# A change to a kernel

A Trainium2 kernel in raw Bass. Each change is traced through the code before it is run; then its result is given, and at the end why.

## The inputs

From the reference program:

~~~python
D_MODEL = 1024
BATCH = 1
SEQ = 512
DEPTH = 1
HEAD_DIM = 64
RET_HEADS = 8
DSA_HEADS = 8
RET_WIDTH = RET_HEADS * HEAD_DIM
DSA_WIDTH = DSA_HEADS * HEAD_DIM
MIX_WIDTH = RET_WIDTH + DSA_WIDTH
IDX_HEADS = 8
IDX_DIM = 64
TOPK_MAX = 256
RET_CHUNK = 128
Q_BLOCK = 128
D_FF = 2816
CONV_WIDTH = 3
ROPE_THETA = 10000.0
EPS = 1e-6
IN_SIZES = (RET_WIDTH, RET_WIDTH, RET_WIDTH, RET_WIDTH,
            DSA_WIDTH, HEAD_DIM, HEAD_DIM,
            IDX_HEADS * IDX_DIM, IDX_DIM, IDX_HEADS)
IN_WIDTH = 4 * RET_WIDTH + DSA_WIDTH + 2 * HEAD_DIM + IDX_HEADS * IDX_DIM + IDX_DIM + IDX_HEADS
DEPTH_2 = 2
N_A_LAYERS = DEPTH_2 // 2
N_B_LAYERS = DEPTH_2 - N_A_LAYERS
HGRN_EXPAND = 128
HGRN_HEADS = D_MODEL // HGRN_EXPAND
HGRN_DK = HGRN_EXPAND
HGRN_DV = D_MODEL // HGRN_HEADS
HGRN_D_KEY = HGRN_HEADS * HGRN_DK
HGRN_D_VAL = HGRN_HEADS * HGRN_DV
HGRN_CHUNK = 64
NSA_HEADS = 16
NSA_KV_HEADS = 4
NSA_GROUP = NSA_HEADS // NSA_KV_HEADS
N_BRANCH = 3
CMP_BLOCK = 32
def setup_inputs(seed=0):
    out = dict(first_inputs(seed))
    for name, value in second_inputs(seed + 1).items():
        if name != "x":
            out[name + "_2"] = value
    return out
def setup_inputs(seed=0):
    import zlib
    import numpy as np
    out = dict(_drawn_inputs(seed))
    spreads = {}
    factors = {'mix_norm_post': 3.308,
     'ffn_norm_pre': 3.174,
     'ffn_norm_post': 4.669,
     'conv_b': 6.691,
     'ada_b_2': 3.399,
     'norm_mix_2': 8.0,
     'norm_ffn_2': 8.0,
     'hgrn_out_norm_2': 8.0,
     'kv_ada_b_2': 8.0,
     'kv_norm_2': 27.059,
     'nsa_k_norm_2': 25.988,
     'cmp_pos_2': 30.129,
     'nsa_q_norm_2': 27.963}
    for name, (base, spread) in spreads.items():
        noise = np.random.default_rng([zlib.crc32(name.encode()), seed]).standard_normal(out[name].shape)
        drawn = base * np.exp(spread * noise) if base else spread * noise
        out[name] = __import__('jax').numpy.asarray(drawn.astype(out[name].dtype))
    for name, factor in factors.items():
        out[name] = (out[name] * factor).astype(out[name].dtype)
    return out
~~~

## The kernel

This version passes the check below. Parts that the changes do not touch are left out, as marked.

~~~python
from contextlib import ExitStack
import numpy as np
import concourse.bass as bass
from concourse import mybir
F32 = mybir.dt.float32
F32R = mybir.dt.float32r
I8 = mybir.dt.int8
ALU = mybir.AluOpType
ACT = mybir.ActivationFunctionType
AX = mybir.AxisListType.X
P = 128
S = 512
NT = S // P
D = 1024
KT = D // P
# ... lines 16 to 18 left out
DFF = 2816
FT = DFF // P
# ... lines 21 to 36 left out
VEC_ROWS = [("mix_norm_pre", 8), ("ffn_norm_pre", 8), ("norm_mix_2", 16), ("norm_ffn_2", 16), ("kv_norm_2", 8), ("c_2", 8)]
# ... lines 38 to 64 left out
def build(nc, io, out):
    ctx = ExitStack()
    with ctx:
# ... lines 68 to 76 left out
        x_hi = over("x_hi", [P, KT, S], 0)
        x_lo = over("x_lo", [P, KT, S], KT * S + 19456)
# ... lines 79 to 95 left out
        vec = sb("vec", [P, 416])
# ... lines 97 to 109 left out
        ident = small[:, 0:128]
# ... lines 111 to 132 left out
        bank_use, bank_fills, bank_frees, turn = {}, [0] * 8, [0] * 8, [0]
        def plan_bank(key, bank=None, counted=True):
            if bank is None:
                bank = turn[0]
                turn[0] = (bank + 1) % 8
            assert key not in bank_use, key
            bank_use[key] = (bank, bank_fills[bank], bank_frees[bank])
            bank_fills[bank] += counted
            bank_frees[bank] += 1
        FULL, FREE = bank_full, bank_free
        def open_bank(key):
            b, _, free = bank_use[key]
            if free > 0:
                nc.tensor.wait_ge(FREE[b], free)
            return ps[:, b]
        def filled(eng, key):
            b, fill, _ = bank_use[key]
            eng.wait_ge(FULL[b], fill + 1)
            return ps[:, b]
        def full(key):
            return FULL[bank_use[key][0]]
        def free(key):
            return FREE[bank_use[key][0]]
        def evacuated(eng, key):
            b, _, f = bank_use[key]
# ... lines 158 to 190 left out
        w_in, w_out = io["w_in"][0], io["w_out"][0]
        P1 = {"iq": [(2688, 512)], "kk": [(2560, 128), (3200, 72)], "aq": [(2048, 512)], "rk": [(512, 512)],
              "rq": [(0, 512)], "rv": [(1024, 512)], "rg": [(1536, 512)]}
        P1_ORDER = ["iq", "kk", "rv", "rk", "rq", "aq", "rg"]
        ROPED = ["iq", "kk", "rk", "rq", "aq"]
        INDEX_UNIT = P1_ORDER.index("rk")
        plan_bank("vec")
        def plan_norm(i):
            for kt in range(KT):
                plan_bank(("xT", i, kt))
        def plan_tok_gemm(name, pieces_of, n_units):
            for u in range(n_units):
                for t in range(NT):
                    plan_bank((name, u, t))
                unit((name, u), pieces_of(u), ("bank", (name, u, NT - 1)))
        ADA_W = [io["ada_w_2"][m] for m in range(4)] + [io["kv_ada_w_2"]]
# ... lines 207 to 235 left out
        def plan_ffn(i, w_up, w_down):
# ... lines 237 to 260 left out
            if i in ada_down:
                plan_bank(("ada_columns", i))
        def plan_out(name, w, n_in=KT):
            for kt in range(n_in):
                plan_bank((name, "T", kt))
            plan_gemm(name, w)
        def plan_gemm(name, w):
            for u in range(2):
                for t in range(NT):
                    plan_bank((name, u, t))
# ... lines 271 to 275 left out
        def t_key(name, i, n):
            return (name, "T", i - i % 2 if copied_together(n) else i)
        def plan_attention(name, n_units, width):
            at = [0]
            def in_turn(key):
                plan_bank(key, 4 + at[0] % 3)
                at[0] += 1
            for j in range(n_units // 4 + 2):
                for i in range(4 * j, min(4 * j + 4, n_units)):
                    plan_bank((name, "S", i), i % 4)
                for i in range(4 * j - 4, min(4 * j, n_units)):
                    if i >= 0 and (i % 2 == 0 or not copied_together(width(i))):
                        in_turn((name, "T", i))
                if j == n_units // 4 + 1:
                    plan_bank((name, "B", (j - 3) // 2), (turn[0] + 4) % 8)
                elif j >= 3 and j % 2:
                    in_turn((name, "B", (j - 3) // 2))
                if j % 2 and j < n_units // 4:
                    plan_bank((name, "O", j // 2), 7, counted=False)
        plan_norm(0)
        P1_PIECES = [(k, q) for k in range(len(P1_ORDER)) for q in range(4)]
        for k, name in enumerate(P1_ORDER):
            loads, at = [], 0
            total = sum(n for _, n in P1[name])
            for c0, n in P1[name]:
# ... lines 301 to 307 stand in the diff
                for t in range(NT):
                    plan_bank((P1_ORDER[k - 1], "T", t), 4 * ((k - 1) % 2) + ((t + 1) % NT if k == 1 else t))
            if k == INDEX_UNIT:
                for t in range(1, NT):
                    for h in range(RH):
                        plan_bank(("index", t, h), h % 4)
            plan_split_unit(name, together(*loads), (name, NT - 1))
        def p1_piece(w, k, q):
            n = sum(c for _, c in P1[P1_ORDER[k]])
            at = (q // 2) * (SLOT // 2) + (q % 2) * 2 * n
            return w[:, at:at + 2 * n]
        for t in range(NT - 1):
            plan_bank(("ret_kv", t), 5 + t)
        for h in range(RH):
            plan_bank(("ret_s", h), h % 4)
        for t in range(NT):
            plan_bank(("ret_o", t), 4 + t)
# ... lines 325 to 328 left out
        plan_ffn(0, io["w_up"][0], io["w_down"][0])
        plan_norm(2)
        hw = io["hgrn_w_in_2"][0]
        H_UNITS = [("hf", 0), ("hf", 1), ("hq", 0), ("hq", 1), ("hg", 0), ("hg", 1), ("hi", 0), ("hi", 1)]
        H_PIECES = [(key, k) for key in H_UNITS for k in range(KT)]
# ... lines 334 to 336 left out
        LEV_FROM = KT * H_UNITS.index(("hg", 0)) + 1
        for key in H_UNITS:
            name, u = key
            for j in range(4):
                plan_bank((name, u, j), j + (4 if name in ("hf", "hq") and u else 0))
# ... lines 342 to 361 left out
        N_UNITS = [("kvc", 0), ("kvs", 0), ("kvs", 1), ("nq", 0), ("nq", 1), ("nq", 2)]
# ... lines 363 to 409 left out
        tiles4 = lambda a: a.rearrange("p (k n) -> p k n", k=4)
# ... lines 411 to 430 left out
        y1 = arena[:, 4096:8192].rearrange("p (k n) -> p k n", k=4)
        f_xn, f_hid, f_tmp = carve([4096, FT * S, 8 * S])
# ... lines 433 to 448 left out
        xn_h = tiles4(h_v)
# ... lines 450 to 463 left out
        y2 = tiles4(h_q)
        (n_xn, n_raw, n_qn, n_qr, n_v, n_k, n_vc, n_hkv) = carve([4096, 6144, 4096, 4096, 2048, 2048, 1024, 4096])
        q_stage = n_qr.rearrange("p (k n) -> p k n", k=KT)
        raw = n_raw.rearrange("p (t h d) -> p t h d", t=NT, h=24)
        qn_t = h_t
        ko = tiles4(n_xn[:, 0:2048])
        rope_g = n_xn[:, 2048:3584].rearrange("p (j t n) -> p j t n", j=3, t=NT)
        qr_t = n_qr.rearrange("p (k n) -> p k n", k=8)
        k_t = tiles4(n_k)
# ... lines 473 to 480 left out
        nsa_tok = tiles4(n_xn)
# ... lines 482 to 484 left out
        cl = n_raw[:, 0:496].rearrange("p (j h c) -> p j h c", j=2, h=8)
        cp = n_raw[:, 512:1024].rearrange("p (j h c) -> p j h c", j=2, h=8)
        cpt = n_raw[:, 1024:1536].rearrange("p (j q n) -> p j q n", j=2, q=2)
        n_tmp = n_raw[:, 3072:4096].rearrange("p (j n) -> p j n", j=2)
        n_ot = n_raw[:, 4096:5120].rearrange("p (j n) -> p j n", j=2)
# ... lines 490 to 496 stand in the diff
            at += r
        CONV = 64
        POS = CONV + 176
        BIAS = POS + 64
        def vcol(name, i=0):
            return vec[:, vec_at[name] + 8 * i:vec_at[name] + 8 * i + 8]
        NORM_OUT = {
# ... lines 504 to 514 left out
        vec_rows = arena[0:64, 8192:8320]
# ... lines 516 to 519 left out
        def rows_of(odd):
            return slice(HD * odd, HD * odd + HD)
# ... lines 522 to 565 left out
        EARLY[2] = [((H_UNITS[0], k), H_UNITS[0], k * S, S) for k in range(3)]
        EARLY[4] = [((N_UNITS[0], k), N_UNITS[0], k * S, S) for k in range(3)]
# ... lines 568 to 572 left out
        def _(sp):
            for t in range(NT):
                sp.dma_start(x_tok[:, t], io["x"][0, t * P:(t + 1) * P, :]).then_inc(s[f"x_in{t}"], 16)
            def load_constants():
                n_rows = 0
                for j in range(3):
                    sp.dma_start(conv_rows[j // 2][44 * (j % 2):44 * (j % 2) + 44, :],
                                 io["conv_w"][0, j].rearrange("(k p) -> k p", p=P)).then_inc(s["rows_in"], 16)
                sp.dma_start(conv_rows[1][44:88, :], io["conv_b"][0].rearrange("(k p) -> k p", p=P)).then_inc(s["rows_in"], 16)
                for kv in range(2):
                    for q in range(2):
                        sp.dma_start(pos_rows[:, kv * 128 + q * 64:kv * 128 + q * 64 + 64], io["cmp_pos_2"][kv]).then_inc(s["rows_in"], 16)
                sp.dma_start(bias_rows[0:96, :], io["ada_b_2"].rearrange("m (k p) -> (m k) p", p=P)).then_inc(s["rows_in"], 16)
                sp.dma_start(bias_rows[96:112, :], io["kv_ada_b_2"].rearrange("(k p) -> k p", p=P)).then_inc(s["rows_in"], 16)
                sp.dma_start(ret_tab, io["c_ret"]).then_inc(s["ret_tab_in"], 16)
                sp.dma_start(small[:, P:], io["c_small"][:, P:]).then_inc(s["consts_in"], 16)
                sp.dma_start(mask_rows, io["c_masks"]).then_inc(s["consts_in"], 16)
                sp.dma_start(out_norm[:, :], io["hgrn_out_norm_2"][0].partition_broadcast(P)).then_inc(s["out_norm_in"], 16)
                sp.dma_start(qk_norm[:, 0, :], io["nsa_q_norm_2"][0].partition_broadcast(P)).then_inc(s["cmp_pos_in"], 16)
                sp.dma_start(qk_norm[:, 1, :], io["nsa_k_norm_2"][1].partition_broadcast(P)).then_inc(s["cmp_pos_in"], 16)
# ... lines 593 to 598 stand in the diff
                    if n >= RING:
                        kind = units[n - RING][1][h]
                        if kind[0] == "bank":
                            filled(sp, kind[1])
                        else:
                            sp.wait_ge(s[kind[1]], kind[2])
                    for dst, src in pieces[h]:
                        sp.dma_start(dst(ring[:, n % RING]), src).then_inc(landed[2 * (n % RING) + h], 16)
        @block.gpsimd
        def _(pool):
            g = nc.gpsimd
            g.memset(ones[:, :], 1.0).then_inc(s["ones_done"], 1)
# ... lines 611 to 618 stand in the diff
            for i, (name, t) in enumerate([(name, t) for name in ROPED if name != "kk" for t in range(NT)]):
                n = NT * ROPED.index(name) + t
                if (name, t) == ("rk", 0):
                    for h in range(4, RH):
                        evacuated(pool, ("index", NT - 1, h))
                pool.wait_ge(s["rope_mul"], 2 * (i + 1))
                evacuated(pool, (name, t))
                o = rk_tok[:, t] if name == "rk" else rope_o[:, n % 2]
# ... lines 627 to 632 stand in the diff
                w = ret_sT[h].rearrange("p (t n) -> p t n", t=NT)
                g.tensor_tensor(w, w, ret_causal.unsqueeze(1).broadcast_to([P, NT, P]), ALU.mult).then_inc(s["decayed"], 1)
            for t in range(NT):
                pool.wait_ge(s["ret_scaled"], t + 1)
# ... lines 637 to 672 left out
        def _(act):
# ... lines 674 to 677 left out
            act.dma_start(small[:, 0:P], io["c_small"][:, 0:P]).then_inc(s["ident_in"], 16)
            for name, r in VEC_ROWS:
                src = io[name]
                src = src.rearrange("a (k p) -> (a k) p", p=P) if len(src.shape) == 2 else src.rearrange("(k p) -> k p", p=P)
                act.dma_start(vec_rows[vec_at[name]:vec_at[name] + r, :], src).then_inc(s["vec_rows_in"], 16)
# ... lines 683 to 715 left out
            def early_highs(i, some):
                for key, slot, at, n in EARLY.get(i, [])[some]:
                    high(key, arrived(act, slot, (0,))[:, at:at + n], w2_hi if i in (2, 4) else w_hi if i else w0_hi)
            def post(stage):
                i = stage + 1
                if i in (2, 4):
                    early_highs(i, slice(0, 3))
                if stage < 2:
# ... lines 724 to 733 left out
                    if i not in (2, 4):
                        early_highs(i, slice(0, 1))
                else:
                    for half, t in PARTS[stage]:
                        if (half, t) == (1, NT - 1) and i not in (2, 4):
                            early_highs(i, slice(0, 1))
                        x_half_square(i, t, half)
                if i not in (2, 4):
                    early_highs(i, slice(1, 2))
            def norm(i):
                if i == 0:
# ... lines 745 to 751 stand in the diff
                if i in MIXER_NORM:
                    if i:
                        act.wait_ge(s["mod_ready"], MOD_READY[NORM_MOD[i]])
                    _, gain, shift = NORM_OUT[i][0]
                    for kt in range(KT):
                        if kt >= 2:
                            act.wait_ge(s["x0_split"], KT * MIXER_NORM[i] + kt - 1)
# ... lines 759 to 764 stand in the diff
                        act.wait_ge(s["mod_ready"], MOD_READY[NORM_MOD[i]])
                    _, gain, shift = NORM_OUT[i][0]
                    for kt in range(KT):
                        if kt >= 4:
                            act.wait_ge(s["x_split"], (KT + FT) * FFN_NORM[i] + kt - 3)
                        p = filled(act, ("xT", i, kt))
                        a.activation(ftmp[:, kt % 4], p, ACT.Identity, scale=gain[:, kt:kt + 1],
                                     bias=0.0 if shift is None else shift[:, kt:kt + 1]).then_inc(free(("xT", i, kt)), 1)
                    return
                act.wait_ge(s["mod_ready"], MOD_READY[NORM_MOD[i]])
                (_, q_gain, q_shift), (_, kv_gain, kv_shift) = NORM_OUT[i]
                for kt in range(KT):
                    if kt >= 2:
                        act.wait_ge(s["x4_split"], kt - 1)
                    p = filled(act, ("xT", i, kt))
                    a.activation(ada_acc[:, kt % 2], p, ACT.Identity, scale=kv_gain[:, kt:kt + 1], bias=kv_shift[:, kt:kt + 1])\
                        .then_inc(s["kv_staged"], 1)
                    a.activation(q_stage[:, kt], p, ACT.Identity, scale=q_gain[:, kt:kt + 1], bias=q_shift[:, kt:kt + 1])\
                        .then_inc(free(("xT", i, kt)), 1)
# ... lines 784 to 792 left out
            def out_parts(n, name):
                for kind, i in OUT_STEPS:
                    if kind == "x":
                        p = filled(act, (name, "T", i))
                        a.activation(x_hi[:, i], p, ACT.Copy).then_inc(s["out_hi"], 1)
# ... lines 798 to 807 left out
            def up_first(i, u):
                for q in range(4):
                    buf = ftmp[:, 4 * (u % 2) + q]
                    if i == 0:
# ... lines 812 to 814 left out
                        if u < 2 and q == 0:
                            act.wait_ge(s["x_split"], KT)
                        p = filled(act, ("up", i, u, q))
                        a.activation(buf, p, ACT.Identity, scale=vec[:, CONV + 88 + n:CONV + 89 + n],
                                     bias=vec[:, CONV + 132 + n:CONV + 133 + n]).then_inc(s["conv_pre"], 1)
# ... lines 820 to 893 left out
            def pt_out(name, i, n_units):
# ... lines 895 to 901 left out
                if copied_together(n):
                    a.activation(PT[:, i % 4:i % 4 + 2, 0:n], p[:, 0:2 * n].rearrange("p (q n) -> p q n", q=2), ACT.Copy)\
                        .then_inc(free((name, "T", i)), 1)
                else:
                    a.activation(PT[:, i % 4, 0:n], p[:, 0:n], ACT.Copy).then_inc(free((name, "T", i)), 1)
# ... lines 907 to 910 left out
            def p1_out(k, t):
# ... lines 912 to 917 left out
                if name == "kk":
                    a.activation(T1["kk"][:, :, t * P:(t + 1) * P], p[:, 0:2 * P].rearrange("p (k n) -> p k n", k=2), ACT.Copy)\
                        .then_inc(free((name, "T", t)), 1)
                    return
                a.activation(T1[name][:, :, t * P:(t + 1) * P], p.rearrange("p (k n) -> p k n", k=4), ACT.Copy)\
                    .then_inc(free((name, "T", t)), 1)
# ... lines 924 to 1013 left out
            for i in range(HH + 3):
# ... lines 1015 to 1023 left out
                if i >= 3:
                    p = filled(act, ("mix2", "T", i - 3))
                    a.activation(x_hi[:, i - 3], p, ACT.Copy).then_inc(s["out_hi"], 1)
# ... lines 1027 to 1065 left out
            for kv in range(2):
                act.dma_start(w2_sb[:, kv], io["cmp_w2_2"][kv].rearrange("(n p) d -> p n d", p=P)).then_inc(s["w2_in"], 16)
# ... lines 1068 to 1110 left out
        def _(dve):
# ... lines 1112 to 1116 left out
            def x_normed(i, t):
# ... lines 1118 to 1120 left out
                v.tensor_scalar(XN[i][:, t], x_tok[:, t], stat[:, 8 + t:9 + t], None, ALU.mult).then_inc(s["xn_ready"], 1)
            def early_lows(i, some):
                for key, slot, at, n in EARLY.get(i, [])[some]:
                    low(key, arrived(dve, slot, (0,))[:, at:at + n], *((w2_lo, w2_hi) if i in (2, 4) else (w_lo, w_hi) if i else (w0_lo, w0_hi)))
            def norm(i):
# ... lines 1126 to 1131 stand in the diff
                            early_lows(0, slice(kt // 2, kt // 2 + 1))
                        evacuated(dve, ("xT", i, kt))
                        v.tensor_copy(x_hi[:, kt], ada_acc[:, kt % 2]).then_inc(s["x0_hi"], 1)
                        dve.wait_ge(s["x0_hi"], KT * MIXER_NORM[i] + kt + 1)
                        v.tensor_tensor((x2_lo if i else x0_lo)[:, kt], ada_acc[:, kt % 2], x_hi[:, kt].bitcast(F32), ALU.subtract)\
                            .then_inc(s["x0_split"], 1)
                    return
                if i in FFN_NORM:
                    for kt in range(KT):
                        evacuated(dve, ("xT", i, kt))
                        v.tensor_copy(x_hi[:, kt], ftmp[:, kt % 4]).then_inc(s["whole_done"], 1)
                        dve.wait_ge(s["whole_done"], KT * FFN_NORM[i] + kt + 1)
                        v.tensor_tensor(x_lo[:, kt], ftmp[:, kt % 4], x_hi[:, kt].bitcast(F32), ALU.subtract)\
                            .then_inc(s["x_split"], 1)
# ... lines 1146 to 1152 stand in the diff
                    dve.wait_ge(s["x4_hi"], kt + 1)
                    v.tensor_tensor(xkv_lo[:, kt], ada_acc[:, kt % 2], xkv_hi[:, kt].bitcast(F32), ALU.subtract).then_inc(s["x4_split"], 1)
            def split_q(kt):
                evacuated(dve, ("xT", 4, kt))
                v.tensor_copy(x_hi[:, kt], q_stage[:, kt]).then_inc(s["x4_hi"], 1)
                dve.wait_ge(s["x4_hi"], KT + kt + 1)
                v.tensor_tensor(xq_lo[:, kt], q_stage[:, kt], x_hi[:, kt].bitcast(F32), ALU.subtract).then_inc(s["x4_split"], 1)
            def y_weighted(stage, half, t):
                key = part_key(stage, half, t)
                p = filled(dve, key)
                f = slice(half * HALF, (half + 1) * HALF)
# ... lines 1164 to 1174 left out
            def post_norm(stage):
                i = stage + 1
                if i == 2:
                    early_lows(i, slice(0, 3))
# ... lines 1179 to 1237 left out
            def out_low(n, name, i):
                dve.wait_ge(s["out_hi"], KT * n + i + 1)
                p = filled(dve, (name, "T", i))
                v.tensor_tensor(x_lo[:, i], p, x_hi[:, i].bitcast(F32), ALU.subtract).then_inc(free((name, "T", i)), 1)
# ... lines 1242 to 1374 left out
            def hid_low(i, k):
                dve.wait_ge(s["hid_hi"], FT * i + k + 1)
                hi, lo = hid_parts(k)
                v.tensor_tensor(lo, hid[:, k], hi.bitcast(F32), ALU.subtract).then_inc(s["x_split"], 1)
# ... lines 1379 to 1406 left out
            def attention(name, bias_ready, finish):
                unit_of, n_units, (L, PB, PT, _), base = ATT[name]
# ... lines 1409 to 1431 left out
                for j in range(n_units // 4 + 2):
# ... lines 1433 to 1435 left out
                        turned(4 * j - 3)
                        turned(4 * j - 1)
                    logits(4 * j + 3)
# ... lines 1439 to 1446 stand in the diff
                n = NT * ROPED.index(name) + t
                p = filled(dve, (name, t))
                if n >= 2:
                    filled(dve, (ROPED[(n - 2) // NT], "T", (n - 2) % NT))
# ... lines 1451 to 1491 left out
            for k, q in P1_PIECES:
                w = arrived(dve, P1_ORDER[k], (q // 2,))
                low((P1_ORDER[k], q), p1_piece(w, k, q), w0_lo, w0_hi)
                if (k, q) == (0, 3):
                    p = filled(dve, "vec2")
                    v.tensor_copy(vec[:, CONV:416], p[:, CONV:416]).then_inc(free("vec2"), 1)
# ... lines 1498 to 1596 left out
            def lev_group(lv, g):
# ... lines 1598 to 1606 left out
                if lv < 0:
                    v.tensor_tensor(HQ[:, pair], HQ[:, pair], HG[:, pair], ALU.mult).then_inc(s["q_scaled"], 1)
                    v.tensor_tensor(diag[:, pair].rearrange("p h (s n) -> p (h s) n", s=NT), p.rearrange("p h (s n) -> p (h s) n", s=NT),
                                    bcast(ident.unsqueeze(1), [P, 2 * NT, P]), ALU.mult).then_inc(free(("lev", lv, g)), 1)
# ... lines 1611 to 1850 left out
            ffn(2)
            post_gate(5, 3)
        @block.tensor
# ... lines 1854 to 1863 stand in the diff
                tr(b[:, 64:152], conv_rows[0], ident[0:88, 0:88])
                tr(b[:, 152:240], conv_rows[1], ident[0:88, 0:88])
                tr(b[:, 240:272], pos_rows[:, 0:128], ident[0:32, 0:32])
                tr(b[:, 272:304], pos_rows[:, 128:256], ident[0:32, 0:32])
                tr(b[:, 304:416], bias_rows, ident[0:112, 0:112]).then_inc(full("vec2"), 1)
            def turn(src, key):
                b = open_bank(key)
# ... lines 1871 to 1886 stand in the diff
                    if t == 0:
                        pe.wait_ge(s["lo_done"], i + 1)
                    hi, lo = [w[:, i % 2, 0:2 * n].rearrange("p (k n) -> p k n", k=2) for w in (wh, wl)]
                    c = slice(t * P, (t + 1) * P)
                    if q == 0:
                        bs[t] = open_bank(bank_keys[t])
                    for k in range(2):
                        b = bs[t][:, 0:n]
                        mm(b, x_hi[:, 2 * q + k, c], hi[:, k], start=((q, k) == (0, 0)), stop=False)
                        mm(b, x_hi[:, 2 * q + k, c], lo[:, k], start=False, stop=False)
                        ins = mm(b, xl[:, 2 * q + k, c], hi[:, k], start=False, stop=((q, k) == (3, 1)))
                        if k == 1 and q == 3:
                            ins.then_inc(full(bank_keys[t]), 1)
# ... lines 1900 to 1903 left out
            def ada_row(m, j):
                pe.wait_ge(s["acc_done"], ADA_N[(m, j)] + 1)
                pe.wait_ge(s["ones_done"], 1)
                b = open_bank(("ada", m, j))
                if j < 4:
                    ada_sums(m, j, b).then_inc(full(("ada", m, j)), 1)
                else:
                    mm(b, ones[:, :], ada_held(m, j), start=True, stop=True).then_inc(full(("ada", m, j)), 1)
            def ada_sums(m, j, b, at=0):
                for k in range(4):
                    ins = mm(b[:, at + k:at + k + 1], ada_held(m, j)[:, k * P:(k + 1) * P], ones[:, 0:1], start=True, stop=True)
                return ins
            def ffn(i):
                for u in range(FFN_UNITS):
                    keys = [("up", i, u, j) for j in range(4)]
# ... lines 1919 to 1938 stand in the diff
                    ins.then_inc(full(keys[3]), 1)
                    for mj in ada_after.get((i, u - 1), []):
                        ada_row(*mj)
                for mj in ada_after.get((i, FFN_UNITS - 1), []):
                    ada_row(*mj)
                bs = [None] * 8
                steps = [(k, t, half) for k in range(FT - 2) for t in range(NT) for half in range(2)]
                steps += [(FT - 4 + q, t, half) for q, t in LAST_ORDER[0:4] for half in range(2)]
                steps += [(FT - 4 + q, t, half) for t in (2, 3) for half in range(2) for q in (2, 3)]
                for k, t, half in steps:
                    n = split_at[("down", i, k)]
                    if (t, half) == (0, 0):
                        pe.wait_ge(s["lo_done"], n + 1)
                        pe.wait_ge(s["x_split"], (KT + FT) * i + KT + k + 1)
                    hh, hl = hid_parts(k)
                    c = slice(t * P, (t + 1) * P)
                    f = slice(half * HALF, (half + 1) * HALF)
                    if k == 0:
                        bs[2 * t + half] = open_bank(("down", i, 2 * t + half))
                    b = bs[2 * t + half]
                    mm(b, hh[:, c], w_hi[:, n % 2, f], start=(k == 0), stop=False)
                    mm(b, hh[:, c], w_lo[:, n % 2, f], start=False, stop=False)
                    ins = mm(b, hl[:, c], w_hi[:, n % 2, f], start=False, stop=(k == FT - 1))
                    if k == FT - 1:
                        ins.then_inc(full(("down", i, 2 * t + half)), 1)
                    elif (t, half) == (NT - 1, 1):
                        ins.then_inc(s["piece_done"], 1)
                if i in ada_down:
                    b = open_bank(("ada_columns", i))
# ... lines 1968 to 1970 left out
                    ins.then_inc(full(("ada_columns", i)), 1)
            def attention(name, turn_half):
                unit_of, n_units, (L, PB, PT, OT), base = ATT[name]
                for j in range(n_units // 4 + 2):
                    for i in range(4 * j, min(4 * j + 4, n_units), 2):
                        pair = [unit_of(i + q) for q in range(2)]
                        banks = [open_bank((name, "S", i + q)) for q in range(2)]
                        for q in range(2):
                            mm(banks[q][:, 0:pair[q]["n"]], pair[q]["q"], pair[q]["k"], start=True, stop=True)\
                                .then_inc(full((name, "S", i + q)), 1)
                    for i in range(4 * j - 4, 4 * j):
                        if 0 <= i < n_units:
# ... lines 1983 to 1991 left out
                            if second or not copied_together(n):
                                ins.then_inc(full(key), 1)
                    if j >= 3 and j % 2:
# ... lines 1995 to 2001 left out
                        ins.then_inc(full((name, "B", g)), 1)
# ... lines 2003 to 2017 left out
            def out_gemm(name, src, wait):
                wait()
                for kt in range(4, KT):
                    turn(lambda t: src[:, t, kt * P:(kt + 1) * P], (name, "T", kt))
                piece_gemm(name)
            def gemm_piece(name, u, q, bs):
                if u == 0:
                    for kt in (2 * q, 2 * q + 1):
                        evacuated(pe, (name, "T", kt))
                split_piece((name, u), q, [(name, u, t) for t in range(NT)], bs, 512)
            def piece_gemm(name, done=0, bs=None):
                for u in range(2):
                    if u or not done:
                        bs = [None] * NT
                    for q in range(0 if u else done, 2 if u else 4):
                        gemm_piece(name, u, q, bs)
                    if u == 1:
                        split_piece((name, u), None, [(name, u, t) for t in range(NT)], bs, 512, order=LAST_ORDER)
            norm(0)
            def index_scores(t, i):
                if i % 2 == 0:
                    return
                if (t, i) == (1, 1):
                    for nm in ("iq", "kk"):
                        for tt in range(NT):
                            evacuated(pe, (nm, "T", tt))
                banks = [open_bank(("index", t, h)) for h in (i - 1, i)]
                for h, b in zip((i - 1, i), banks):
                    r = rows_of(h % 2)
                    mm(b[:, 0:(t + 1) * P], T1["iq"][r, h // 2, t * P:(t + 1) * P], T1["kk"][r, 1, 0:(t + 1) * P],
# ... lines 2048 to 2053 stand in the diff
                    bs = [None] * NT
                scores = (lambda i, t=q + 1: index_scores(t, i)) if k == INDEX_UNIT and q < NT - 1 else None
                split_piece(name, q, [(name, t) for t in range(NT)], bs, sum(c for _, c in P1[name]), x0_lo, w0_hi, w0_lo, beside=scores)
                if (k, q) == (0, 2):
                    other_rows()
                if k and P1_ORDER[k - 1] in ROPED:
                    before = P1_ORDER[k - 1]
# ... lines 2061 to 2065 left out
                    b = open_bank((before, "T", q))
                    turned = rk_tok[:, q] if before == "rk" else rope_o[:, i % 2]
                    nb = 2 if before == "kk" else 4
                    for c in range(nb):
                        ins = tr(b[:, c * P:(c + 1) * P], turned[:, c * P:(c + 1) * P], ident)
                    ins.then_inc(full((before, "T", q)), 1)
            for tt in range(NT):
                evacuated(pe, ("rv", tt))
            for t in range(NT - 1):
                b = open_bank(("ret_kv", t))
                for g in range(4):
                    c = slice(g * P, (g + 1) * P)
                    ins = mm(b[:, c], rk_tok[:, t, c], rv_tok[:, t, c], start=True, stop=True)
                ins.then_inc(full(("ret_kv", t)), 1)
            for nm in ("rk", "rq", "aq"):
                for tt in range(NT):
                    evacuated(pe, (nm, "T", tt))
            for g in range(RH // 2):
                banks = [open_bank(("ret_s", 2 * g + q)) for q in range(2)]
                for m in range(NT):
                    c = slice(m * P, (m + 1) * P)
                    for q in range(2):
                        ins = mm(banks[q][:, c], T1["rk"][rows_of(q), g, c], T1["rq"][rows_of(q), g, c], start=True, stop=True)
                        if m == NT - 1:
                            ins.then_inc(full(("ret_s", 2 * g + q)), 1)
# ... lines 2091 to 2093 left out
            for h in range(RH):
                f = slice(h * HD, (h + 1) * HD)
                pe.wait_ge(s["decayed"], h + 1)
                for t in range(NT):
# ... lines 2098 to 2100 left out
                    if h == RH - 1:
                        ins.then_inc(full(("ret_o", t)), 1)
# ... lines 2103 to 2114 left out
            def lev_products(lv, g):
# ... lines 2116 to 2124 left out
                open_bank(("lev", lv, g))
                if lv >= 5:
                    c = 1 << lv
                    for j in range(2):
                        for at in range(0, S, 2 * c):
                            r = at % P
                            ins = mm(ps[r:r + c, 4 + 2 * (g % 2) + j, at + c:at + 2 * c], HK[:, 2 * g + j, at:at + c],
                                     HQ[:, 2 * g + j, at + c:at + 2 * c], start=True, stop=True)
                    ins.then_inc(full(("lev", lv, g)), 1)
                    return
                for j in range(2):
                    for at in range(0, S, 32):
# ... lines 2137 to 2142 stand in the diff
                pe.wait_ge(s["lo_done"], n + 1)
                pe.wait_ge(s["x0_split"], KT + k + 1)
                hi, lo = w2_hi[:, n % 3], w2_lo[:, n % 3]
                if k == 0:
                    bs = [None] * 4
                for j in range(4):
                    if k == 0:
                        bs[j] = open_bank((name, u, j))
                    c = slice(j * P, (j + 1) * P)
                    for w, x, first, last in ((hi, x_hi, True, False), (lo, x_hi, False, False), (hi, x2_lo, False, True)):
                        start, stop = first and k == 0, last and k == KT - 1
                        if name in ("hq", "hf"):
                            ins = mm(bs[j], w[:, c], x[:, k], start=start, stop=stop)
                        else:
                            ins = mm(bs[j], x[:, k, c], w, start=start, stop=stop)
                    if k == KT - 1:
                        ins.then_inc(full((name, u, j)), 1)
                if k < KT - 1:
                    ins.then_inc(s["piece_done"], 1)
                after_piece = KT * H_UNITS.index(key) + k - LEV_FROM
# ... lines 2163 to 2169 left out
            for i in range(HH + 3):
                if i < HH:
# ... lines 2172 to 2176 left out
                    mm(b[:, 0:P], K[:, 0], Q[:, 1], start=True, stop=True)
                    mm(b[:, P:2 * P], K[:, 2], Q[:, 3], start=True, stop=True).then_inc(full(("far", h, 0)), 1)
                    b = open_bank(("far", h, 1))
                    mm(b[:, 0:P], k8[:, h], Q[:, 2], start=True, stop=True)
                    mm(b[:, P:2 * P], k8[:, h], q8[:, h], start=True, stop=True)
                    mm(b[:, 2 * P:3 * P], K[:, 1], Q[:, 2], start=True, stop=True)
                    mm(b[:, 3 * P:4 * P], K[:, 1], q8[:, h], start=True, stop=True).then_inc(full(("far", h, 1)), 1)
                if 1 <= i <= HH:
# ... lines 2185 to 2190 left out
                    b = open_bank(("ho", h))
                    for t in range(NT):
                        for m in range(t + 1):
                            w = diag[:, h, t * P:(t + 1) * P] if m == t else far[:, h % 4, FAR_AT[m, t]:FAR_AT[m, t] + P]
                            ins = mm(b[:, t * P:(t + 1) * P], w, v_tok[:, m, h * P:(h + 1) * P], start=(m == 0), stop=(m == t))
                    ins.then_inc(full(("ho", h)), 1)
                if i >= 3:
# ... lines 2198 to 2202 left out
                        gemm_piece("mix2", 0, i - HH - 1, mix2_banks)
                    evacuated(pe, ("ho", i - 3))
                    turn(lambda t: v_tok[:, t, (i - 3) * P:(i - 2) * P], ("mix2", "T", i - 3))
            piece_gemm("mix2", 2, mix2_banks)
# ... lines 2207 to 2212 stand in the diff
                pe.wait_ge(s["lo_done"], n + 1)
                pe.wait_ge(s["x4_split"], (KT if name == "nq" else 0) + k + 1)
                m = N_WIDTH[key]
                hi, lo = w2_hi[:, n % 3, 0:m], w2_lo[:, n % 3, 0:m]
                xh, xl = (x_hi, xq_lo) if name == "nq" else (xkv_hi, xkv_lo)
                if k == 0:
                    bs = [None] * 4
                for j in range(4):
                    if k == 0:
                        bs[j] = open_bank((name, u, j))
                    c = slice(j * P, (j + 1) * P)
                    for w, x, first, last in ((hi, xh, True, False), (lo, xh, False, False), (hi, xl, False, True)):
                        start, stop = first and k == 0, last and k == KT - 1
                        if name == "kvc":
                            ins = mm(bs[j], w[:, c], x[:, k], start=start, stop=stop)
                        else:
                            ins = mm(bs[j][:, 0:m], x[:, k, c], w, start=start, stop=stop)
                    if k == KT - 1:
                        ins.then_inc(full((name, u, j)), 1)
# ... lines 2232 to 2236 left out
            for t in range(NT):
                pe.wait_ge(s["rope2_done"], t + 1)
                b = open_bank(("kT", t))
                for c in range(4):
                    ins = tr(b[:, c * P:(c + 1) * P], ko[:, t, c * P:(c + 1) * P], ident)
                ins.then_inc(full(("kT", t)), 1)
            def cmp_first(kv, n):
# ... lines 2244 to 2248 left out
                ins.then_inc(full(("cmp1", kv, n)), 1)
            def cmp_second():
# ... lines 2251 to 2260 left out
                ins.then_inc(full("cmp2"), 1)
            def cmp_turn():
# ... lines 2263 to 2266 left out
                ins.then_inc(full("cmpT"), 1)
            def q_turn(i):
                for n, src in enumerate((n_a, n_o)):
# ... lines 2270 to 2276 left out
                    ins.then_inc(full(("nT", i, n)), 1)
# ... lines 2278 to 2292 left out
            for i in range(len(GROUPS) + 2):
                if i < len(GROUPS):
# ... lines 2295 to 2299 left out
                    ins.then_inc(full(("cS", i)), 1)
                if 1 <= i <= len(GROUPS):
# ... lines 2302 to 2306 left out
                    ins.then_inc(full(("cT", i - 1)), 1)
                if i >= 2:
# ... lines 2309 to 2314 left out
                    ins.then_inc(full(("cO", i - 2)), 1)
# ... lines 2316 to 2326 left out
def kernel(**inputs):
# ... lines 2328 to 2330 left out
    arrays, io = {}, {}
    given = {n: np.ascontiguousarray(inputs[n]) for n in _INS}
    given.update(shape_constants())
    for name, a in given.items():
        arrays[f"in_{name}"] = a
        io[name] = nc.dram_tensor(f"in_{name}", a.shape, mybir.dt.from_np(a.dtype), kind="ExternalInput").ap()
# ... lines 2337 to 2340 left out
~~~

## The check

Each version is built for the chip and then run in the instruction-level simulator with its race detector on. The run must end, and the outputs must be finite and agree with the reference within bounds. A version can fail by a data race, a semaphore race, a deadlock, NaN or inf, wrong values, a read of memory that it has not written, or a refusal by the build. The simulator fills memory that was never written with NaN and refuses most reads of bytes that still belong to an earlier tile.

## Change 1, to the kernel above

~~~diff
--- before.py
+++ after.py
@@ -301,7 +301,7 @@
                 loads.append(columns(w_in, c0, n, at, total))
                 at += n
             for t in range(NT):
-                plan_bank((name, t), 4 * (k % 2) + ((t + 1) % NT if k == 0 else t))
+                plan_bank((name, t), t + 1 if k == 0 else 4 + (t + 1) % NT if k == 1 else 4 * (k % 2) + t)
             if k == 0:
                 plan_bank("vec2", 7)
             if k and P1_ORDER[k - 1] in ROPED:
@@ -490,7 +490,7 @@
         gates = n_hkv[:, 3072:3264].rearrange("p (t g) -> p t g", t=NT)
         gates_e = n_hkv[:, 3264:3456].rearrange("p (t g) -> p t g", t=NT)
         y3 = tiles4(n_qn)
-        XN = {0: y1, 1: tiles4(f_xn), 2: xn_h, 3: tiles4(f_xn), 4: tiles4(n_xn), 5: tiles4(f_xn)}
+        XN = {0: y1, 1: tiles4(f_xn), 2: xn_h, 3: tiles4(f_xn), 4: tiles4(n_raw[:, 0:4096]), 5: tiles4(f_xn)}
         vec_at, at = {}, 0
         for n, r in VEC_ROWS:
             vec_at[n] = at
@@ -593,6 +593,8 @@
                 sp.dma_start(qk_norm[:, 2, :], io["nsa_k_norm_2"][2].partition_broadcast(P)).then_inc(s["cmp_pos_in"], 16)
                 sp.dma_start(cmp_norm[:, :], io["nsa_k_norm_2"][0].partition_broadcast(P)).then_inc(s["cmp_pos_in"], 16)
             for n, (pieces, _) in enumerate(units):
+                if n == 0:
+                    sp.wait_ge(s["x_in1"], 16)
                 if n == 1:
                     load_constants()
                 for h in range(2):
@@ -611,8 +613,6 @@
             g.memset(av_tok[:, NT], 0.0).then_inc(s["zero_done"], 1)
             def load_row(src, i, n):
                 pool.dma_start(row[:, i, :], src.partition_broadcast(P)).then_inc(s["row_in"], 16)
-            load_row(io["mix_norm_post"][0], 0, 0)
-            load_row(io["ffn_norm_post"][0], 1, 0)
             def load_gate(m):
                 pool.wait_ge(s["x_ready_v"], STAGE_DONE[m])
                 pool.dma_start(row[:, m % 2, :], io["ada_b_2"][m, 2 * D:3 * D].partition_broadcast(P)).then_inc(s[f"gate_row_in{m % 2}"], 16)
@@ -627,6 +627,8 @@
                 if n >= 2:
                     filled(pool, (ROPED[(n - 2) // NT], "T", (n - 2) % NT))
                 g.tensor_tensor(o, rope_a[:, n % 2], rope_b[:, n % 2], ALU.add).then_inc(s["rope_done"], 1)
+            load_row(io["mix_norm_post"][0], 0, 0)
+            load_row(io["ffn_norm_post"][0], 1, 0)
             pool.wait_ge(s["ret_tab_in"], 16)
             for h in range(RH):
                 evacuated(pool, ("ret_s", h))
@@ -745,7 +747,7 @@
                     for t in range(NT):
                         act.wait_ge(s[f"x_in{t}"], 16)
                         x_rms(0, t)
-                    early_highs(0, slice(0, 2))
+                    early_highs(0, slice(0, 1))
                     evacuated(act, "vec")
                 norm_out(i)
             def norm_out(i):
@@ -759,6 +761,8 @@
                         p = filled(act, ("xT", i, kt))
                         a.activation(ada_acc[:, kt % 2], p, ACT.Identity, scale=gain[:, kt:kt + 1],
                                      bias=0.0 if shift is None else shift[:, kt:kt + 1]).then_inc(free(("xT", i, kt)), 1)
+                        if kt == 1:
+                            early_highs(i, slice(1, 2) if i == 0 else slice(0, 0))
                     return
                 if i in FFN_NORM:
                     if i >= 2:
@@ -1126,6 +1130,9 @@
                 if i == 0:
                     for t in range(NT):
                         x_normed(0, t)
+                        if t == 1:
+                            p = filled(dve, "vec")
+                            v.tensor_copy(vec[:, 0:CONV], p[:, 0:CONV]).then_inc(free("vec"), 1)
                 if i in MIXER_NORM:
                     for kt in range(KT):
                         if i == 0 and kt in (0, 2):
@@ -1146,7 +1153,6 @@
                         if kt == 1:
                             early_lows(i, slice(1, 2))
                     return
-                filled(dve, ("xT", i, KT - 1))
                 for kt in range(KT):
                     dve.wait_ge(s["kv_staged"], kt + 1)
                     v.tensor_copy(xkv_hi[:, kt], ada_acc[:, kt % 2]).then_inc(s["x4_hi"], 1)
@@ -1439,8 +1445,6 @@
                     if j >= 3 and j % 2:
                         finish((j - 3) // 2, base)
             v.memset(eps[:, :], EPS).then_inc(s["e_done"], 1)
-            p = filled(dve, "vec")
-            v.tensor_copy(vec[:, 0:CONV], p[:, 0:CONV]).then_inc(free("vec"), 1)
             norm(0)
             def roped(k, t):
                 name = P1_ORDER[k]
@@ -1854,10 +1858,14 @@
         def _(pe):
             mm = nc.tensor.matmul
             tr = nc.tensor.transpose
+            def keep_busy(b, n, t=0):
+                for _ in range(n):
+                    tr(b[:, t * P:(t + 1) * P], ident, ident)
             pe.wait_ge(s["ident_in"], 16)
-            pe.wait_ge(s["vec_rows_in"], 16 * len(VEC_ROWS))
-            b = open_bank("vec")
-            tr(b[:, 0:64], vec_rows, ident[0:64, 0:64]).then_inc(full("vec"), 1)
+            def vec_turn():
+                pe.wait_ge(s["vec_rows_in"], 16 * len(VEC_ROWS))
+                b = open_bank("vec")
+                tr(b[:, 0:64], vec_rows, ident[0:64, 0:64]).then_inc(full("vec"), 1)
             def other_rows():
                 pe.wait_ge(s["rows_in"], ROWS_IN)
                 b = open_bank("vec2")
@@ -1871,16 +1879,27 @@
                 for t in range(NT):
                     ins = tr(b[:, t * P:(t + 1) * P], src(t), ident)
                 ins.then_inc(full(key), 1)
+            BUSY = {0: (15, 0, 0, 0), 1: (0, 36, 0, 0), 2: (0, 36, 0, 0), 3: (0, 13, 7, 0), 4: (0, 0, 0, 13), 5: (0, 13, 7, 0)}
             def norm(i):
                 banks = [open_bank(("xT", i, kt)) for kt in range(4)]
-                for t in range(NT):
-                    pe.wait_ge(s["xn_ready"], NT * i + t + 1)
-                    for kt in range(4):
+                def tiles(t, kts):
+                    for kt in kts:
                         ins = tr(banks[kt][:, t * P:(t + 1) * P], XN[i][:, t, kt * P:(kt + 1) * P], ident)
                         if t == NT - 1:
                             ins.then_inc(full(("xT", i, kt)), 1)
-                for kt in range(4, KT):
-                    turn(lambda t: XN[i][:, t, kt * P:(kt + 1) * P], ("xT", i, kt))
+                for t in range(2):
+                    keep_busy(banks[0], BUSY[i][t], t)
+                    pe.wait_ge(s["xn_ready"], NT * i + t + 1)
+                    tiles(t, range(4))
+                if i == 0:
+                    vec_turn()
+                banks += [open_bank(("xT", i, kt)) for kt in range(4, KT)]
+                for t in range(2):
+                    tiles(t, range(4, KT))
+                for t in range(2, NT):
+                    keep_busy(banks[0], BUSY[i][t], t)
+                    pe.wait_ge(s["xn_ready"], NT * i + t + 1)
+                    tiles(t, range(KT))
             def split_piece(key, qs, bank_keys, bs, n, xl=x_lo, wh=w_hi, wl=w_lo, order=None, beside=None):
                 for q, t in order or [(qs, t) for t in range(NT)]:
                     i = split_at[(key, q)]
@@ -1919,20 +1938,26 @@
                     bs = [None] * 4
                     for q in range(4):
                         n = split_at[("up", i, u, q)]
+                        if (u, q) == (0, 0):
+                            keep_busy(open_bank(keys[0]), 12)
                         pe.wait_ge(s["lo_done"], n + 1)
-                        if u == 0:
+                        if u == 0 and q:
                             pe.wait_ge(s["x_split"], (KT + FT) * i + 2 * q + 2)
                         wh, wl = [w[:, n % 2].rearrange("p (k n) -> p k n", k=2) for w in (w_hi, w_lo)]
-                        for j in range(4):
-                            if q == 0:
+                        steps = [(j, k) for j in range(4) for k in range(2)]
+                        if (u, q) == (0, 0):
+                            steps = [(j, k) for k in range(2) for j in range(4)]
+                        for j, k in steps:
+                            if (u, q) == (0, 0) and j == 0:
+                                pe.wait_ge(s["x_split"], (KT + FT) * i + k + 1)
+                            if (q, k) == (0, 0):
                                 bs[j] = open_bank(keys[j])
                             c = slice(j * P, (j + 1) * P)
-                            for k in range(2):
-                                first, last = (q, k) == (0, 0), (q, k) == (3, 1)
-                                mm(bs[j], wh[:, k, c], x_hi[:, 2 * q + k], start=first, stop=False)
-                                mm(bs[j], wh[:, k, c], x_lo[:, 2 * q + k], start=False, stop=False)
-                                ins = mm(bs[j], wl[:, k, c], x_hi[:, 2 * q + k], start=False, stop=last)
-                            if q == 3 and j < 3:
+                            first, last = (q, k) == (0, 0), (q, k) == (3, 1)
+                            mm(bs[j], wh[:, k, c], x_hi[:, 2 * q + k], start=first, stop=False)
+                            mm(bs[j], wh[:, k, c], x_lo[:, 2 * q + k], start=False, stop=False)
+                            ins = mm(bs[j], wl[:, k, c], x_hi[:, 2 * q + k], start=False, stop=last)
+                            if last and j < 3:
                                 ins.then_inc(full(keys[j]), 1)
                         if q < 3:
                             ins.then_inc(s["piece_done"], 1)
@@ -2048,6 +2073,8 @@
                        start=True, stop=True).then_inc(full(("index", t, h)), 1)
             for k, q in P1_PIECES:
                 name = P1_ORDER[k]
+                if (k, q) == (0, 0):
+                    keep_busy(open_bank((name, 0)), 14)
                 if k == 0:
                     pe.wait_ge(s["x0_split"], 2 * q + 2)
                 if q == 0:
@@ -2137,6 +2164,7 @@
                         r, c = at % P, slice(at, at + 32)
                         ins = mm(ps[r:r + 32, 4 + 2 * (g % 2) + j, c], HK[:, 2 * g + j, c], HQ[:, 2 * g + j, c], start=True, stop=True)
                 ins.then_inc(full(("lev", lv, g)), 1)
+            keep_busy(open_bank((*H_UNITS[0], 0)), 12)
             for key, k in H_PIECES:
                 name, u = key
                 n = split_at[(key, k)]
@@ -2207,6 +2235,7 @@
             norm(3)
             ffn(1)
             norm(4)
+            keep_busy(open_bank((*N_UNITS[0], 0)), 12)
             for key, k in N_PIECES:
                 name, u = key
                 n = split_at[(key, k)]
~~~

### Trace

1. The diff, hunk by hunk:
- Banks: `("iq", t)` goes from 1,2,3,0 to 1,2,3,4; `("kk", t)` goes from 4,5,6,7 to 5,6,7,4.
- `XN[4]` moves from `n_xn` to `n_raw[:, 0:4096]`.
- SP waits `x_in1` ≥ 16 before unit 0.
- The two `load_row` calls on Pool move after the rope loop.
- ACT: the second early high of norm 0 moves to after kt = 1 in `norm_out`.
- DVE: the copy of bank "vec" moves into `norm(0)` after t = 1.
- DVE: `filled(dve, ("xT", i, KT - 1))` is dropped for norm 4.
- PE: new `keep_busy`; the "vec" transpose becomes `vec_turn()`; `norm` opens all eight banks and goes by tile.
- PE: `ffn` starts with k outer in the first piece and waits `x_split` per k; four more `keep_busy` calls are added, before `up`, `iq`, `hf` and the first N unit.

2. Banks at the start. `plan_bank("vec")` takes 0 and `turn` becomes 1, so `("xT", 0, kt)` takes 1,2,3,4,5,6,7,0. Question: does `vec_turn()` in the middle of `norm(0)` block? PE opens 1..4, transposes tiles 0 and 1, then opens bank 0 with free = 0 and fills it. DVE has done `x_normed(0, 0)` and `x_normed(0, 1)`, meets `filled(dve, "vec")`, copies and frees it. PE then opens 5,6,7 and 0, the last with FREE[0] ≥ 1. DVE needs nothing more from PE in between, and ACT reaches `evacuated(act, "vec")` after its four `x_rms`. This closes on the free that the moved copy carries.

3. `keep_busy` in `norm(0)`: 15 transposes of `ident` into bank 1, columns 0:128. `ident` was awaited by `pe.wait_ge(s["ident_in"], 16)`. The following tile 0, kt = 0 transpose rewrites the same columns on the same engine, and the Trainium skill states that PSUM writes of matmuls land in issue order. No new reader sees the dummy data, because the full increment sits on t = 3. Operands are SBUF inputs and a PSUM output, as in the existing transposes.

4. Early split order. ACT runs early high 0, then "vec", then kt = 0 and 1, then early high 1. DVE at kt = 0 runs early low 0, and at kt = 2 runs early low 1. ACT needs `x0_split` ≥ 1 only at kt = 2, after early high 1 is issued; DVE can supply kt = 0 and 1 before that. No cycle arises here.

5. `keep_busy(open_bank((name, 0)), 14)` opens bank 1, waiting for the free of `("xT", 0, 0)` by ACT. That ACT loop depends on DVE, not on later PE work. Then `split_piece` at (0, 0) opens the same bank and writes from `start=True`. This closes.

6. The new assignment of `iq` and `kk`, bank 4. Its users in plan order begin `("xT", 0, 3)`, `("iq", 3)`, `("kk", 3)`. So `bank_use[("kk", 3)]` has free = 2, and `open_bank` issues `nc.tensor.wait_ge(FREE[b], free)`, that is FREE[4] ≥ 2: `iq` tile 3 must have been released.

7. When does PE ask for it? For (k, q) = (1, 0), `split_piece` walks t = 0..3 with `if q == 0: bs[t] = open_bank(bank_keys[t])`. The banks are 5, 6, 7, 4. Bank 7 wants "vec2" freed, which DVE does at its piece (0, 3). At t = 3 PE waits for `("iq", 3)`, still inside the first piece of `kk`.

8. Who releases `("iq", 3)`? It is a roped unit. In `roped`, `n = NT * ROPED.index(name) + t` gives n = 0..3 for `iq`. DVE takes `p = filled(dve, (name, t))`, then for n ≥ 2 runs `filled(dve, (ROPED[(n - 2) // NT], "T", (n - 2) % NT))`. For t = 2 this is `("iq", "T", 0)`, and for t = 3 it is `("iq", "T", 1)`. The multiplications out of `p` lie in omitted lines after this wait.
Could the bank be released before it? The printed order takes `p` and then waits, so DVE's use of that bank follows the wait; a release ahead of it would hand the bank away under a pending read. Pool also has `evacuated(pool, (name, t))`, which waits for the release and does not give it.

9. Who fills `("iq", "T", 1)`? It lies in bank 2, as third fill after `("xT", 0, 1)` and `("iq", 1)`, so DVE waits for FULL[2] ≥ 3. PE fills it under `if k and P1_ORDER[k - 1] in ROPED`, with `before` = `iq` and k = 1, by `b = open_bank((before, "T", q))` placed after the `split_piece` call of the same (k, q). So `("iq", "T", 0)` follows the whole of piece (1, 0), and `("iq", "T", 1)` the whole of piece (1, 1).

10. Closing the loop: PE in piece (1, 0), t = 3, waits for the release of `iq` tile 3. DVE cannot rope tile 2 until `("iq", "T", 0)` is full, nor tile 3 until `("iq", "T", 1)`. Both are later on PE's own queue, and the Trainium skill states that matmuls start and complete in program order and only weight loads are pulled ahead. Pool's adds for tiles 2 and 3 wait on `("iq", "T", 0)` and `("iq", "T", 1)` too. Nothing breaks this.

11. Is the same cycle in the version before? There `("iq", 3)` was in bank 0 and `kk` in 4..7. Bank 0 was next opened for `("iq", "T", 3)`, after piece (1, 3), when transposes 0..2 are already issued. So the cycle comes from bank 4 being shared by `("iq", 3)` and `("kk", 3)`.

12. A second instance: `("kk", "T", t)` is still planned at 4 + t, so `("kk", "T", 0)` opens bank 4 and needs `("kk", 3)` released. Tile 3 has n = 7 and waits for `("kk", "T", 1)`, which comes after `("kk", "T", 0)` on PE. If `kk` goes through `roped` as n implies, this blocks as well.

13. Remaining places. SP's `x_in1` wait follows its own four loads. The moved `load_row` calls sit behind rope work, so they would only be late. `XN[4]` in `n_raw` and the dropped `filled` wait in norm 4 depend on overlays in omitted lines (`xkv_hi`, `hid_parts`), so they are not judged. In `ffn`, each k waits `x_split` ≥ k + 1 before reading that k, and accumulation starts only at (q, k) = (0, 0). The other `keep_busy` banks are reopened by the same engine and overwritten with `start`.

14. Ranking: the cycle of steps 6 to 10 is met in the second projection unit on every schedule, before norm 4 or any FFN. Nothing earlier was found unordered. The forecast is a hang with PE at FREE[4] ≥ 2 and DVE at the full of `("iq", "T", 0)`.

Verdict before the run: it deadlocks (chance of passing: 4 in 100).

### Result

The version deadlocked.

~~~text
DeadlockException: Deadlock detected!
simulate(): machine quiescent with 19 timeline(s) still parked — deadlock:
  Core 0: ACT waits for PE, PE waits for ACT.
  Core 0: ACT is stuck at I-845 (Activation, kernel.py:926): bank_full1 (Sem101) is 2 and must be >= 3. PE I-9015 (Matmult, kernel.py:2097) would add 1, but comes 10 instructions after I-9004, where PE is stuck; 103 more instructions would add to it.
  Core 0: PE is stuck at I-9004 (Matmult, kernel.py:1914): bank_free4 (Sem112) is 1 and must be >= 2. ACT I-865 (Activation, kernel.py:923) would add 1, but comes 12 instructions
~~~

## Trying a fix

Steps 6 to 10 of the trace found it. PE's stop is the wait of `("kk", 3)` for bank_free4 >= 2, the release of `("iq", 3)`; ACT's is bank_full1 >= 3, the fill of `("iq", "T", 0)`. The message is cut after 12 instructions. Step 12's `("kk", "T", 0)` clash goes too.

~~~diff
--- before.py
+++ after.py
@@ -302,5 +302,5 @@
                 at += n
             for t in range(NT):
-                plan_bank((name, t), t + 1 if k == 0 else 4 + (t + 1) % NT if k == 1 else 4 * (k % 2) + t)
+                plan_bank((name, t), 4 * (k % 2) + ((t + 1) % NT if k == 0 else t))
             if k == 0:
                 plan_bank("vec2", 7)
~~~

`iq` again takes banks 1, 2, 3, 0 and `kk` 4 to 7, so no `kk` tile waits for an unroped `iq` tile, and each turned tile reuses its source's bank. `("iq", 3)` now waits for `("xT", 0, 7)`, which ACT and DVE release without later PE work. The reordered norm, dummy transposes and FFN waits stay. The remaining risk is the overlay of `XN[4]` with the dropped wait, which likely rests on left-out lines the deadlock may have hidden. Chance of passing: 76 in 100.

The patched version passed the check.

The pass confirms that restoring the banks of `iq` and `kk` removes the deadlock, though the patched version was not run on a chip. The patch cures the fault and gives up only the bank move; keeping `t + 1` would mean replanning the turned tiles and `kk` as well. The forecast says that "ACT and DVE release" `("xT", 0, 7)`; ACT alone does, by `.then_inc(free(("xT", i, kt)), 1)`, while DVE supplies `x0_split`. No hunk was tested alone.

## Why change 1 failed

A bank may be taken over only if the release that the taker awaits does not hang on an instruction later in the taker's own queue. The rule comes from the code: its own semaphore waits form the cycle. Before the change `("iq", 3)` sat in bank 0, whose next user was `("iq", "T", 3)`. The Trainium skill states that matmuls complete in program order, so a chip would hang too (not run).

The trace in hindsight. Steps 6 to 10 decided it, and they hold. The message shows ACT beside PE, where step 14 named DVE; DVE's place is not printed. The ACT instruction that it names for bank_free4, at line 923 of the changed file, is the copy of a turned `kk` tile and not the release of `("iq", 3)`. The release of `iq` tile 3 in step 8 and the path of `kk` through `roped` in step 12 rested on left-out lines. The second cycle of step 12 lay behind the first and was not reached; the patched version lacks it, since `("kk", 3)` and `("kk", "T", 3)` share bank 7 there. That version keeps `XN[4]` in `n_raw` and still lacks the dropped `filled` wait, so its pass answers step 13 in the simulator only.

To carry over. When a change moves tiles to other PSUM banks, list each bank's users in plan order. For every reuse check that the release it awaits does not depend on an instruction that stands later on the waiting engine's own queue.
